# A change to a kernel

A Trainium2 kernel in raw Bass. Each change is traced through the code before it is run; then its result is given, and at the end why.

## The inputs

From the reference program:

~~~python
D_MODEL = 1024
BATCH = 1
SEQ = 512
DEPTH = 2
DEC_BATCH = 8
DEC_SEQ = 1
PAST_LEN = 4096
PAGE_SIZE = 128
N_ATT_LAYERS = (DEPTH + 1) // 2
N_CONV_LAYERS = DEPTH // 2
ATT_WIDTH = D_MODEL // 2
N_ATT_HEADS = 4
ATT_HD = ATT_WIDTH // (2 * N_ATT_HEADS)
Q_BLOCK = 128
N_BUCKETS = 32
MAX_DISTANCE = 128
RG_WIDTH = D_MODEL // 2
RG_BLOCKS = 8
RG_BD = RG_WIDTH // RG_BLOCKS
RG_CONV = 4
RG_C = 8.0
SC_WIDTH = D_MODEL
SC_CONV = 3
N_KEYS = 128
N_EXPERTS = N_KEYS * N_KEYS
PEER_HEADS = 8
PEER_KDIM = 256
PEER_TOPK = 16
PEER_BLOCK = 256
EPS = 1e-6
SPLIT_A = (ATT_WIDTH, 2 * ATT_WIDTH, 3 * ATT_WIDTH, 3 * ATT_WIDTH + RG_WIDTH)
IN_A_WIDTH = 3 * ATT_WIDTH + 2 * RG_WIDTH
kernel_name = "hybrid_diffattn_rglru_shortconv_peer_step"
~~~

The reference program's inputs, by name, type and shape:

~~~text
x_prompt: float32 [1, 512, 1024]
x_sample: float32 [8, 1, 1024]
cache_k: float32 [1, 320, 128, 4, 128]
cache_v: float32 [1, 320, 128, 4, 128]
page_table: int32 [8, 32]
state_rglru_h: float32 [1, 8, 512]
state_rglru_conv: float32 [1, 8, 3, 512]
state_sconv: float32 [1, 8, 2, 1024]
rel_bias: float32 [32, 4]
norm_mix: float32 [2, 1024]
norm_ffn: float32 [2, 1024]
norm_final: float32 [1024]
w_in_a: float32 [1, 1024, 2560]
w_out_a: float32 [1, 1024, 1024]
lambda_q1: float32 [1, 64]
lambda_k1: float32 [1, 64]
lambda_q2: float32 [1, 64]
lambda_k2: float32 [1, 64]
subln_g: float32 [1, 128]
rg_conv_w: float32 [1, 4, 512]
rg_conv_b: float32 [1, 512]
rg_wa: float32 [1, 8, 64, 64]
rg_ba: float32 [1, 512]
rg_wi: float32 [1, 8, 64, 64]
rg_bi: float32 [1, 512]
rg_lambda: float32 [1, 512]
w_in_c: float32 [1, 1024, 3072]
sc_conv_w: float32 [1, 3, 1024]
w_out_c: float32 [1, 1024, 1024]
peer_wq: float32 [2, 1024, 2048]
peer_keys: float32 [2, 8, 2, 128, 128]
peer_u: float32 [2, 16384, 1024]
peer_v: float32 [2, 16384, 1024]
~~~

## The kernel

This version passes the check below. Parts that the changes do not touch are left out, as marked.

~~~python
import math
from contextlib import ExitStack
import concourse.bass as bass
import numpy as np
from concourse import mybir
F32 = mybir.dt.float32
I32 = mybir.dt.int32
U32 = mybir.dt.uint32
ALU = mybir.AluOpType
ACT = mybir.ActivationFunctionType
AX = mybir.AxisListType
P = 128
D = 1024
KD = D // P
SEQ = 512
TILES = SEQ // P
DEC = 8
TOK = SEQ + DEC
HALF = TOK // 2
HEADS = 4
HD = 64
AW = 512
PAST = 4096
PAGES = PAST // P
NPHYS = 320
RB = 4
RGC = 4
SCC = 3
BUCKETS = 32
PH = 8
TOPK = 16
NKEY = 128
NEXP = NKEY * NKEY
HC = 2 * PH
SEL = PH * TOPK
EPS = 1e-6
LOW = -3.0e38
MASK = -1.0e30
LAM0 = 0.8 - 0.6 * math.exp(0.0)
BLK = 512
PG = 4
NG = PAGES // PG
GP = PG * P
SUB = GP // P
PSLOTS = 4
GSLOTS = 8
GBODY = 2 * GSLOTS
LAST = SEL // GBODY
GRP = 4
DT = 2
GT = TILES - DT
NCH = NEXP // P
RANGES = 4
CH = NCH // RANGES
CB = 4
OT = DT * P // CH
DP = DEC * PH
DK = DEC * SEL // P
DG = 2 * DK // GRP
PRM = dict(conv_w=0, conv_b=16, ba=20, bi=24, lam=28, subln=32, sconv=33)
NPRM = 33 + KD * SCC
def bucket(dist):
    exact = BUCKETS // 2
    n = np.maximum(dist, 0)
    nf = np.maximum(n, 1).astype(np.float32)
    far = exact + (np.log(nf / np.float32(exact)) / np.float32(math.log(128 / exact))
                   * np.float32(BUCKETS - exact)).astype(np.int32)
    return np.where(n < exact, n, np.minimum(far, BUCKETS - 1))
# ... lines 69 to 95 left out
    def __init__(self, eng, sem):
        self.eng, self.sem, self.n = eng, sem, 0
    def __call__(self, ins):
        self.n += 1
        ins.then_inc(self.sem, 1)
        self.eng.wait_ge(self.sem, self.n)
    def clear(self):
        self.eng.sem_clear(self.sem)
        self.n = 0
def wait_apart(eng, go, sem, value):
    eng.wait_ge(sem, value)
    eng.sem_inc(go, 1)
def rows(t):
    return P if t < TILES else DEC
def cols(t):
    return slice(t * P, t * P + rows(t))
def build(nc, ins, outs):
    with ExitStack() as ctx:
        program(nc, ins, outs, ctx)
def program(nc, ins, outs, ctx):
    def sb(name, shape, dt=F32):
        return ctx.enter_context(nc.sbuf_tensor(name, shape, dt))
    def sem(name):
        return ctx.enter_context(nc.semaphore(name))
# ... lines 120 to 123 left out
    ident = sb("ident", [P, P])
    ones = sb("ones", [P, P])
    rep = sb("rep", [DEC, P])
    small = sb("small", [P, 16 + 16 + DEC + P + 1])
# ... lines 128 to 132 left out
    AREA = 36860
    area = sb("area", [P, AREA])
    def at(off, *shape):
        n = math.prod(shape)
        assert off + n <= AREA, (off, shape)
        v = area[:, off:off + n]
        if len(shape) == 2:
            v = v.rearrange("p (a b) -> p a b", a=shape[0])
        elif len(shape) == 3:
            v = v.rearrange("p (a b c) -> p a b c", a=shape[0], b=shape[1])
        return v
# ... lines 144 to 196 left out
    i16f = at(25344, HC, TOPK)
    cand = at(25600, PH, 256)
    s16 = at(27648, PH, TOPK)
    c16 = area[:, 27776:27904].bitcast(U32)
    chi = area[:, 27904:28032].bitcast(U32)
# ... lines 202 to 206 left out
    e2s = at(28808, SEL)
    gsum = at(28800, PH)
    scd = area[0:DP, 24576:24576 + 2 * NKEY].rearrange("p (c n) -> p c n", c=2)
    pqd = at(35820, 2, PH, DP)
    e2o0 = [at(8192 + i * OT * P, OT, P) for i in range(2)]
    e1o0 = [at(10240 + i * OT * CH, OT, CH) for i in range(2)]
# ... lines 213 to 220 left out
    dix = area[:, 30584:30592].bitcast(I32)
    ddot = at(30592, PH)
    dcf = at(30600, PH)
    dw = at(30608, PH, DEC)
    G = [at(i * CH * DT * P, CH, DT * P) for i in range(2)]
    us = [at(16384 + i * D, KD, P) for i in range(4)]
# ... lines 227 to 229 left out
    ga = at(25088, 2, DT * P)
    cT = at(25600, 2, DT * P)
    ring = [at(30700 + i * D, D) for i in range(6)] + [hn[:, i, :] for i in range(2)]
    xrep = gain[:, :]
    ps = [ctx.enter_context(nc.psum_tensor(f"ps{i}", [P, 512], F32)) for i in range(8)]
# ... lines 235 to 243 left out
    aready, afree = sem("aready"), sem("afree")
# ... lines 245 to 261 left out
    scfree = sem("scfree")
    chosen = sem("chosen")
    expd = sem("expd")
    rland = [sem(f"rland{i}") for i in range(2)]
    rfree = sem("rfree")
    wqland = sem("wqland")
    efree = sem("efree")
    uland = [sem(f"uland{i}") for i in range(4)]
    vland = [sem(f"vland{i}") for i in range(2)]
    uready = sem("uready")
    gelud = sem("gelud")
    mulr = sem("mulr")
    vdn = sem("vdn")
    oready = sem("oready")
    gready = sem("gready")
    gevac = sem("gevac")
    ydone, yfree = sem("ydone"), sem("yfree")
    peerover = sem("peerover")
    dexs = sem("dexs")
    keyl = sem("keyl")
    dotd = sem("dotd")
    geld = sem("geld")
    decs = sem("decs")
    pqz = sem("pqz")
    queried = sem("queried")
    repd = sem("repd")
    peerd = sem("peerd")
    sconst = sem("sconst")
    meansq, rstd, dnorm = sem("meansq"), sem("rstd"), sem("dnorm")
    headq, headd = sem("headq"), sem("headd")
    lamq, lamd, hland = sem("lamq"), sem("lamd"), sem("hland")
    AST = (16, 48)
    block = ctx.enter_context(nc.Block())
    W_ORDER = [("w_in_a", j) for j in range(5)] + [("w_out_a", j) for j in range(2)] + \
              [("w_in_c", j) for j in (2, 3, 4, 5, 0, 1)] + [("w_out_c", j) for j in range(2)]
    A_QB = 2 * (TILES + 1) + 3 * (TILES + 1) + 2 * 2 * RB + 2 * TILES + DEC + 1
    A_PEER = 2 * (TILES + 1) + PH + 1 + HC // 4 * (2 * TILES - 1) + DT + 2
    A_CG = A_QB + 2 * HEADS + 2 * HEADS * TILES + 4 * RB + A_PEER + 2 * (TILES + 1) + 2 * KD
    A_BG = A_CG + 2 * KD
    GROUPS = GT * 2 * SEL // GRP + 2 * PH // GRP
    n_stores = [0]
    @block.sync
    def _(sp):
        for c, v in (("c_ident", ident[:, :]), ("c_sel", selb[:, :, :]), ("c_rep", rep[:, :]),
                     ("c_small", small[:, :]), ("prm", prm[:, :])):
            sp.dma_start(v, ins[c]).then_inc(consts, 16)
        for i, n in enumerate(("lambda_q1", "lambda_k1", "lambda_q2", "lambda_k2")):
            sp.dma_start(lamv[:, i, :], ins[n].broadcast_to([P, HD])).then_inc(consts, 16)
        sp.dma_start(h0s[:, :, :], ins["h0"]).then_inc(hland, 16)
        sp.dma_start(xd[:, :, :, 0:RGC - 1], ins["rgbuf"]).then_inc(hland, 16)
        x3 = ins["x_prompt"].rearrange("(t p) d -> p t d", p=P)
        sp.dma_start(xs[:, 0:TILES, :], x3).then_inc(xland, 16)
        sp.dma_start(xs[0:DEC, TILES, :], ins["x_sample"]).then_inc(xland, 16)
        for i in range(PG):
            sp.dma_start(pgi[i * (P // PG):(i + 1) * (P // PG), :],
                         ins["page_table"][i:i + 1, :].broadcast_to([P // PG, DEC * NG])).then_inc(ptl, 16)
        nblk = [0]
        def weight(k=1):
            for _ in range(k):
                n = nblk[0]
                name, j = W_ORDER[n]
                if n >= 2:
                    sp.wait_ge(wused, n - 1)
                sp.dma_start(wr[:, n % 2, :, :], ins[name][j]).then_inc(wland[n % 2], 16)
                nblk[0] += 1
        weight(5)
        for h in range(HEADS):
            sp.wait_ge(toepl, h + 1)
            sp.dma_start(ins["skew"][h], wide).then_inc(stored, 16)
            n_stores[0] += 1
            sp.wait_ge(stored, 16 * n_stores[0])
            n = SEQ + P - 1
            src = bass.AP(ins["skew"].tensor, h * P * n + P - 1, [[n - 1, P], [1, SEQ]])
            sp.dma_start(bias[:, h, :], src).then_inc(pt_, 16)
            sp.wait_ge(pt_, 16 * (h + 1))
        sp.wait_ge(rgst, 1)
        weight(2)
        def tables(l):
            sp.wait_ge(mixin, 5 + l)
            sp.wait_ge(tpost, 16 * (7 + l))
            sp.wait_ge(sconst, 16 * (8 + 2 * l))
            for j in range(4):
                sp.dma_start(wqs[j], ins[f"wq{l}"][j]).then_inc(wqland, 16)
            sp.wait_ge(chosen, (l + 1) * (TILES + 2))
            with sp.Fori(0, NCH // CB) as j:
                for c in range(CB):
                    wait_apart(sp, go, uready, j * CB + (l * NCH + c + 1))
                    sp.dma_start(us[c], ins[f"peer_ut{l}"][bass.ds(j * (CB * P) + c * P, P), :, :])\
                        .then_inc(uland[c], 16)
                    wait_apart(sp, go, vdn, j * CB + (l * NCH + c + 1))
                    sp.dma_start(vs[c % 2], ins[f"peer_v{l}"][bass.ds(j * (CB * P) + c * P, P), :])\
                        .then_inc(vland[c % 2], 16)
        tables(0)
        sp.wait_ge(peerover, 1)
        weight(6)
        weight(2)
        tables(1)
        assert nblk[0] == len(W_ORDER)
        y3 = outs["y_prompt"].rearrange("(t p) d -> p t d", p=P)
        for t in range(TILES + 1):
            sp.wait_ge(normed, 4 * (TILES + 1) + t + 1)
            dst = y3[:, t, :] if t < TILES else outs["y_sample"]
            sp.dma_start(dst, hn[0:rows(t), t, :]).then_inc(stored, 16)
            n_stores[0] += 1
        sp.wait_ge(stored, 16 * (n_stores[0]))
        sp.wait_ge(sconst, 16 * 10)
    @block.gpsimd
    def _(pool):
        pool.memset(ones[:, :], 1.0).then_inc(go, 1)
        pool.wait_ge(go, 1)
        def page_gathers(cache, g0):
            with pool.Fori(0, DEC) as b:
                pool.sem_clear(pool_s)
                for g in range(NG):
                    if g % PSLOTS == 0:
                        o = g % (2 * PSLOTS)
                        pool.tensor_copy(pgs[:, o:o + PSLOTS], pgi[:, bass.ds(b * NG + g, PSLOTS)]).then_inc(pool_s, 1)
                    wait_apart(pool, go, kfree, b * NG + (g0 + g + 1))
                    pool.wait_ge(pool_s, g // PSLOTS + 1)
                    o = g % (2 * PSLOTS)
                    pool.indirect_dma_start(pages[:, g % PSLOTS, :, :].rearrange("p a c -> p (a c)"), None, ins[cache],
                                            bass.IndirectOffsetOnAxis(ap=pgs[:, o:o + 1], axis=0))\
                        .then_inc(kland[g % PSLOTS], 16)
        pool.wait_ge(pgready, 1)
        page_gathers("cache_k", 0)
        page_gathers("cache_v", DEC * NG)
        def group(l, what, idx, half):
            for i in range(GRP):
                r = half * GRP + i
                pool.indirect_dma_start(ring[r], None, ins[what + str(l)],
                                        bass.IndirectOffsetOnAxis(ap=idx[:, i:i + 1], axis=0)).then_inc(rland[half], 16)
        def gathers(l, what, tile_ix, g0):
            with pool.Fori(0, LAST) as i:
                pool.sem_clear(pool_s)
                for n in range(GBODY // GRP):
                    if n % 2 == 0:
                        o = n // 2 * GSLOTS
                        pool.tensor_copy(ixs[:, o:o + GSLOTS], tile_ix[:, bass.ds(i * GBODY + o, GSLOTS)])\
                            .then_inc(pool_s, 1)
                    wait_apart(pool, go, rfree, i * (GBODY // GRP) + (g0 + n + 1))
                    pool.wait_ge(pool_s, n // 2 + 1)
                    group(l, what, ixs[:, n * GRP:(n + 1) * GRP], n % 2)
        for l in range(2):
            base = l * GROUPS
            pool.wait_ge(mixin, 5 + l)
            pool.memset(pqd, 0.0).then_inc(pqz, 1)
            pool.wait_ge(chosen, l * (TILES + 2) + 2)
            for n, what in enumerate(("peer_u", "peer_v")):
                for half in range(2):
                    pool.wait_ge(rfree, base + 2 * n + half + 1)
                    group(l, what, dix[:, half * GRP:(half + 1) * GRP], half)
            for t in reversed(range(GT)):
                pool.wait_ge(chosen, l * (TILES + 2) + (3 if t == GT - 1 else 6))
                g0 = base + DG + (GT - 1 - t) * 2 * SEL // GRP
                gathers(l, "peer_u", eix[:, t, :], g0)
                gathers(l, "peer_v", eix[:, t, :], g0 + SEL // GRP)
    @block.tensor
    def _(pe):
        na, nv, nb = [0], [0], [0]
        turns = [4, 0]
        def abank():
            g = na[0]
            na[0] += 1
            if g >= 4:
                pe.wait_ge(afree, g - 3)
            return ps[g % 4]
        def vbank():
            g = nv[0]
            nv[0] += 1
            k, since = turns
            if g - since >= k:
                pe.wait_ge(vfree, g - k + 1)
            return ps[4 + (g - since) % k]
        def take_turns(k):
            pe.wait_ge(vfree, nv[0])
            turns[:] = [k, nv[0]]
        def wblock():
            n = nb[0]
            nb[0] += 1
            pe.wait_ge(wland[n % 2], 16 * (n // 2 + 1))
            return wr[:, n % 2, :, :]
        def transposes(norm):
            for t in range(TILES + 1):
                r = rows(t)
                pe.wait_ge(normed, norm * (TILES + 1) + t + 1)
                for k0 in range(0, KD, 4):
                    b = abank()
                    for k in range(4):
                        m = pe.transpose(b[:, k * P:k * P + r], hn[0:r, t, (k0 + k) * P:(k0 + k + 1) * P],
                                         ident[0:r, 0:r])
                    m.then_inc(aready, 1)
        def natural(bank_of, ready, lhs):
            w = wblock()
            for t in range(TILES + 1):
                b = bank_of()
                for k in range(KD):
                    m = pe.matmul(b[0:rows(t), :], lhs[:, k, cols(t)], w[:, k, :], start=(k == 0), stop=(k == KD - 1))
                m.then_inc(ready, 1)
            pe.wait_ge(ready, (na if bank_of is abank else nv)[0])
            pe.sem_inc(wused, 1)
        def tlayout(bank_of, ready, counter):
            w = wblock()
            for c in range(BLK // P):
                for half in range(2):
                    b = bank_of()
                    for k in range(KD):
                        m = pe.matmul(b[:, 0:HALF], w[:, k, c * P:(c + 1) * P], hT[:, k, half * HALF:(half + 1) * HALF],
                                      start=(k == 0), stop=(k == KD - 1))
                    m.then_inc(ready, 1)
            pe.wait_ge(ready, counter[0])
            pe.sem_inc(wused, 1)
# ... lines 473 to 477 left out
        transposes(0)
        pe.wait_ge(afree, na[0])
        for _ in range(3):
            natural(abank, aready, hT)
        for _ in range(2):
            tlayout(abank, aready, na)
        pe.wait_ge(afree, na[0])
        for t in range(TILES):
            for part in range(2):
# ... lines 487 to 491 left out
        for b_ in range(DEC):
            b = abank()
            pe.matmul(b[:, :], selb[:, b_, :], z[0:DEC, TILES, 0:AW], start=True, stop=True).then_inc(aready, 1)
        pe.wait_ge(sconst, 16 * 6)
        b = abank()
        for i in range(SUB + 1):
            m = pe.matmul(b[:, i * HEADS:(i + 1) * HEADS], ohd[:, i, :], rbs, start=True, stop=True)
        m.then_inc(aready, 1)
        for h in range(HEADS):
            pe.wait_ge(acts, h + 1)
            for c0 in (0, 320):
                b = abank()
                pe.matmul(b[:, 0:min(320, SEQ + P - 1 - c0)], rbw, ohs[:, c0:min(c0 + 320, SEQ + P - 1)],
                          start=True, stop=True).then_inc(aready, 1)
        pe.wait_ge(mixin, 1)
        b = vbank()
        pe.transpose(b[0:64, 0:P], kq[:, 0:64], ident[:, :]).then_inc(vready, 1)
        pe.wait_ge(mixin, 2)
        b = vbank()
        pe.matmul(b[:, 0:64], ones[0:64, :], kq[0:64, 64:128], start=True, stop=True).then_inc(vready, 1)
        pe.wait_ge(mixin, 3)
        b = vbank()
        pe.matmul(b[:, 0:64], ones[:, :], kq[:, 0:64], start=True, stop=True).then_inc(vready, 1)
        take_turns(3)
        o = ps[7]
        def values(g):
            b_, j = divmod(g, NG)
            if j == 0:
                if b_:
                    pe.wait_ge(ofree, b_)
                pe.matmul(o[0:8, :], s[0:DEC, b_, PAGES, :], z[0:DEC, TILES, 2 * AW:3 * AW],
                          start=True, stop=False, skip_group_check=True)
            pe.wait_ge(kland[g % PSLOTS], 16 * ((DEC * NG + g) // PSLOTS + 1))
            for i in range(SUB):
                m = pe.matmul(o[0:8, :], s[:, b_, j * SUB + i, :], pages[:, g % PSLOTS, i, :],
                              start=False, stop=(j == NG - 1 and i == SUB - 1), skip_group_check=True)
            m.then_inc(kfree, 1)
            if j == NG - 1:
                pe.wait_ge(kfree, PSLOTS + DEC * NG + g + 1)
                pe.sem_inc(odone, 1)
        def logits(n):
            h, i = divmod(n, TILES)
            keys_n = (i + 1) * P
            for c in range(2):
                b = vbank()
                pe.matmul(b[:, 0:keys_n], qT[c * HD:(c + 1) * HD, h, i * P:(i + 1) * P],
                          kT[c * HD:(c + 1) * HD, h, 0:keys_n], start=True, stop=True).then_inc(vready, 1)
        blocks_n = HEADS * TILES
        each = DEC * NG // blocks_n
        logits(0)
        for n in range(blocks_n):
# ... lines 543 to 551 left out
            m.then_inc(aready, 1)
            pe.wait_ge(afree, na[0])
            b = abank()
            for kb in range(i + 1):
# ... lines 556 to 558 left out
            if i == TILES - 1:
                pe.wait_ge(asm_, h + 1)
                b = vbank()
                pe.matmul(b[:, :], ones[:, :], sq, start=True, stop=True).then_inc(vready, 1)
        pe.wait_ge(ofree, DEC)
        for b_ in range(DEC):
            for h in range(HEADS):
                m = pe.matmul(o[:, b_ * 8 + 2 * h:b_ * 8 + 2 * h + 2], obs[:, b_, h * P:(h + 1) * P],
                              ident[0:8, 2 * h:2 * h + 2], start=True, stop=True, skip_group_check=True)
        m.then_inc(odone, 1)
        take_turns(4)
        pe.wait_ge(mixin, 4)
        b = vbank()
        pe.matmul(b[:, 0:32], ones[:, :], kq[:, 32:64], start=True, stop=True).then_inc(vready, 1)
        pe.wait_ge(rgst, 1)
        pe.wait_ge(sconst, 16 * 8)
        for m_ in range(2):
            for c in range(RB):
                for half in range(2):
                    b = abank()
                    pe.matmul(b[:, 0:HALF], wab[:, m_, c, :], xc[:, c, half * HALF:(half + 1) * HALF],
                              start=True, stop=True).then_inc(aready, 1)
        pe.wait_ge(mixin, 5)
        for _ in range(2):
            natural(vbank, vready, cat)
        def peer(l, norm):
            transposes(norm)
            pe.wait_ge(afree, na[0])
            pe.wait_ge(wqland, 64 * (l + 1))
            pe.wait_ge(keyl, 16 * (l + 1))
            def queries(t):
                for g in range(HC // 4):
                    b = abank()
                    for c in range(4):
                        for k in range(KD):
                            m = pe.matmul(b[:, c * P:c * P + P], wqs[g][:, k, c * P:(c + 1) * P], hT[:, k, cols(t)],
                                          start=(k == 0), stop=(k == KD - 1))
                    m.then_inc(aready, 1)
                return na[0]
            def last_queries():
                for h in range(PH):
                    b = abank()
                    for c in range(2):
                        hc, n = 2 * h + c, P + DEC
                        for k in range(KD):
                            m = pe.matmul(b[:, c * n:(c + 1) * n], wqs[hc // 4][:, k, hc % 4 * P:(hc % 4 + 1) * P],
                                          hT[:, k, SEQ - P:TOK], start=(k == 0), stop=(k == KD - 1))
                    m.then_inc(aready, 1)
            def scores(slot, got):
                pe.wait_ge(afree, got)
                for g in range(HC // 4):
                    b = abank()
                    for c in range(4):
                        m = pe.matmul(b[:, c * P:(c + 1) * P], pq[:, slot, 4 * g + c, :],
                                      keys[:, 4 * g + c, :], start=True, stop=True)
                    m.then_inc(aready, 1)
            def turn(t):
                pe.wait_ge(chosen, l * (TILES + 2) + 4 + t)
                b = abank()
                for i, v in enumerate((e1f, e2s, coef)):
                    m = pe.transpose(b[:, i * P:(i + 1) * P], v, ident[:, :])
                m.then_inc(aready, 1)
            def gates(n, c, e2, e1):
                wait_apart(pe, go, oready, n + 1)
                wait_apart(pe, go, gevac, n + 1)
                for i in range(OT):
                    m = pe.matmul(ps[6 + c % 2][:, i * CH:(i + 1) * CH], e2[c % 2][:, i, :], e1[c % 2][:, i, :],
                                  start=True, stop=True)
                m.then_inc(gready, 1)
            last_queries()
            got = na[0]
            pe.wait_ge(afree, got)
            b = abank()
            for c in range(2):
                for h in range(PH):
                    m = pe.matmul(b[0:DP, c * P:(c + 1) * P], pqd[:, c, h, :], keys[:, 2 * h + c, :],
                                  start=(h == 0), stop=(h == PH - 1))
            m.then_inc(aready, 1)
            scores(0, got)
            pe.wait_ge(chosen, l * (TILES + 2) + 1)
            b = vbank()
            for i, shift in enumerate((ident[0:DP, :], kq[0:DP, 0:P])):
                m = pe.matmul(b[:, 0:2 * DK].rearrange("p (a k) -> p a k", a=2), shift,
                              e2f[0:DP, :, i * DK:(i + 1) * DK], start=(i == 0), stop=(i == 1))
            m.then_inc(vready, 1)
            q0 = queries(0)
            for c in range(2):
                b = abank()
                pe.matmul(b[:, :], rep[:, :], hn[0:DEC, TILES, c * 512:(c + 1) * 512], start=True, stop=True)\
                    .then_inc(aready, 1)
            q1 = queries(1)
            scores(1, q0)
            q2 = queries(2)
            pe.wait_ge(aready, na[0])
            pe.sem_inc(queried, 1)
            pe.wait_ge(decs, l + 1)
            b0, b1 = vbank(), vbank()
            for k in range(DK):
                if k % GRP == 0:
                    pe.wait_ge(rland[k // GRP], 64 * (l * (GROUPS // 2) + 2))
                for c, b in enumerate((b0, b1)):
                    m = pe.matmul(b[0:DEC, :], dw[:, k, :], ring[k][:, c * 512:(c + 1) * 512],
                                  start=(k == 0), stop=(k == DK - 1))
                if k % GRP == GRP - 1:
                    m.then_inc(rfree, 1)
            pe.wait_ge(rfree, l * GROUPS + DG + 2)
            pe.sem_inc(vready, 2)
            scores(0, q1)
            turn(0)
            pe.wait_ge(vfree, nv[0])
            for n in range(CH // 2):
                gates(l * NCH + n, n, e2o0, e1o0)
            scores(1, q2)
            turn(1)
            for n in range(CH // 2, CH):
                gates(l * NCH + n, n, e2o0, e1o0)
            pe.wait_ge(afree, na[0])
            pe.wait_ge(chosen, (l + 1) * (TILES + 2))
            for i in range(4):
                pe.matmul(ps[2 + i][:, :], ones[:, :], cT[:, :, :], start=True, stop=False, skip_group_check=True)
            def first(n, c):
                wait_apart(pe, go, gelud, n + 1)
                wait_apart(pe, go, uland[c], (n - c) * 4 + 16)
                for k in range(KD):
                    m = pe.matmul(ps[c % 2][:, 0:DT * P], us[c][:, k, :], hT[:, k, 0:DT * P],
                                  start=(k == 0), stop=(k == KD - 1))
                m.then_inc(uready, 1)
            def second(n, c):
                wait_apart(pe, go, mulr, n + 3)
                wait_apart(pe, go, vland[c % 2], (n - c) * 8 + 16 * (c // 2 + 1))
                for t in range(DT):
                    for h in range(2):
                        m = pe.matmul(ps[2 + 2 * t + h][:, :], cT[:, c % 2, t * P:(t + 1) * P],
                                      vs[c % 2][:, h * 512:(h + 1) * 512], start=False, stop=False, skip_group_check=True)
                m.then_inc(vdn, 1)
            first(l * NCH, 0)
            def chunks(j, r, more=True):
                for c in range(CB):
                    n = j * CB + (l * NCH + r * CH + c)
                    if more or c < CB - 1:
                        first(n + 1, (c + 1) % CB)
                    if r < RANGES - 1:
                        gates(n + CH, c, e2oh, e1oh)
                    second(n, c)
            for r in range(RANGES):
                with pe.Fori(0, CH // CB - (r == RANGES - 1)) as j:
                    chunks(j, r)
            chunks(CH // CB - 1, RANGES - 1, more=False)
            pe.wait_ge(vdn, (l + 1) * NCH + 2)
            pe.sem_inc(ydone, 1)
            pe.wait_ge(yfree, l + 1)
        peer(0, 1)
        transposes(2)
        pe.wait_ge(afree, na[0])
        for _ in range(2):
            tlayout(abank, aready, na)
        for _ in range(2):
            tlayout(vbank, vready, nv)
        for _ in range(2):
            tlayout(abank, aready, na)
        pe.wait_ge(mixin, 6)
        for _ in range(2):
            natural(vbank, vready, cat)
        peer(1, 3)
    @block.scalar
    def _(act):
        na = [0]
        step = Chain(act, act_s)
        def take():
            g = na[0]
            na[0] += 1
            act.wait_ge(aready, g + 1)
            return ps[g % 4]
        def roots(n):
            act.wait_ge(meansq, n + 1)
            v = st[:, 40:40 + TILES + 1]
            act.activation(v, v, ACT.Sqrt).then_inc(rstd, 1)
        def t_out(norm):
            roots(norm)
            for t in range(TILES + 1):
                r = rows(t)
                for k0 in range(0, KD, 4):
                    b = take()
                    act.copy(hT[:, k0:k0 + 4, cols(t)],
                             b[:, :].rearrange("p (k c) -> p k c", k=4)[:, :, 0:r]).then_inc(afree, 1)
        act.dma_start(gain[:, :], ins["gain0"].broadcast_to([P, D])).then_inc(gland, 16)
        act.sem_inc(gelud, 2)
        act.sem_inc(gevac, 2)
        act.wait_ge(lamq, 1)
        step(act.activation(st[:, 8:10], st[:, 8:10], ACT.Exp))
        act.activation(st[:, 24:28], st[:, 24:28], ACT.Exp).then_inc(lamd, 1)
        t_out(0)
        act.wait_ge(normed, TILES + 1)
        act.wait_ge(aready, na[0])
        for j in range(3):
            for t in range(TILES + 1):
                b = take()
                act.copy(z[0:rows(t), t, j * AW:(j + 1) * AW], b[0:rows(t), :]).then_inc(afree, 1)
        for j in range(2):
            for c in range(RB):
                b = take()
                if j == 0:
                    act.copy(xp[:, c, RGC - 1:RGC - 1 + HALF], b[:, 0:HALF]).then_inc(afree, 1)
                else:
                    act.copy(grT[:, c, 0:HALF], b[:, 0:HALF]).then_inc(afree, 1)
                b = take()
                if j == 0:
                    step(act.copy(xp[:, c, RGC - 1 + HALF:RGC - 1 + SEQ], b[:, 0:SEQ - HALF]))
                    act.copy(xd[:, c, :, RGC - 1], b[:, SEQ - HALF:HALF]).then_inc(afree, 1)
                else:
                    act.copy(grT[:, c, HALF:TOK], b[:, 0:HALF]).then_inc(afree, 1)
        act.wait_ge(afree, na[0])
        act.dma_start(ohd, ins["c_ohd"]).then_inc(sconst, 16)
        act.dma_start(rbs, ins["rel_bias"]).then_inc(sconst, 16)
        act.dma_start(rb0, ins["rel_bias"][0:1, :].broadcast_to([DEC, HEADS])).then_inc(sconst, 16)
        act.dma_start(ohs, ins["c_oh"]).then_inc(sconst, 16)
        act.dma_start(rbx[0:BUCKETS, :], ins["rel_bias"]).then_inc(sconst, 16)
# ... lines 776 to 792 left out
        for c in range(2):
# ... lines 794 to 797 left out
            else:
                m.then_inc(afree, 1)
        act.wait_ge(afree, na[0])
        act.wait_ge(sconst, 16 * 6)
        for h in range(HEADS):
            if h:
                act.wait_ge(aready, na[0])
            act.copy(rbw, rbx[:, h:h + 1].broadcast_to([BUCKETS + 1, P])).then_inc(acts, 1)
            if h:
# ... lines 807 to 811 left out
            act.copy(wide[:, 320:SEQ + P - 1], b[:, 0:SEQ + P - 1 - 320]).then_inc(afree, 1)
            act.wait_ge(afree, na[0])
            act.sem_inc(toepl, 1)
        act.wait_ge(kdone, 1)
        act.activation(s[:, :, :, :], s[:, :, :, :], ACT.Exp).then_inc(expd, 1)
        def exps(n):
            w, m = (n % TILES + 1) * P, AST[n % 2]
            for c in range(2):
                act.wait_ge(scored, 2 * n + c + 1)
                act.activation(lg[:, n % 2, c, 0:w], lg[:, n % 2, c, 0:w], ACT.Exp,
                               bias=st[:, m + c:m + c + 1], accum_out=st[:, m + 2 + c:m + 3 + c]).then_inc(expd, 1)
        exps(0)
        for n in range(HEADS * TILES):
            h, i = divmod(n, TILES)
            if n + 1 < HEADS * TILES:
                exps(n + 1)
            if n % 2 == 1:
                act.wait_ge(odone, n // 2 + 1)
                act.copy(obs[:, n // 2, :], ps[7][0:8, :]).then_inc(ofree, 1)
            b = take()
            act.copy(pT[:, 0:(i + 1) * P], b[:, 0:(i + 1) * P]).then_inc(afree, 1)
            b = take()
            step(act.copy(cat[:, h, i * P:(i + 1) * P], b[:, 0:P]))
            act.sem_inc(afree, 1)
            if i == TILES - 1:
                act.activation(sq, cat[:, h, 0:SEQ], ACT.Square).then_inc(asm_, 1)
                act.wait_ge(headq, h + 1)
                act.activation(rs, rs, ACT.Sqrt).then_inc(headd, 1)
        act.wait_ge(dnorm, 1)
        act.activation(kq[:, 64:96], kq[:, 64:96], ACT.Sqrt).then_inc(dnorm, 1)
        act.wait_ge(rgst, 1)
        act.dma_start(wab[:, 0, :, :], ins["wa_bd"]).then_inc(sconst, 16)
        act.dma_start(wab[:, 1, :, :], ins["wi_bd"]).then_inc(sconst, 16)
        for m_, dst in enumerate((gr_, gi_)):
            for c in range(RB):
                for half in range(2):
                    b = take()
                    o = PRM["ba" if m_ == 0 else "bi"] + c
                    act.activation(dst[:, c, half * HALF:(half + 1) * HALF], b[:, 0:HALF], ACT.Sigmoid,
                                   bias=prm[:, o:o + 1]).then_inc(afree, 1)
        act.wait_ge(afree, na[0])
        act.wait_ge(rgst, 2)
        for c in range(RB):
            step(act.activation(gr_[:, c, :], gr_[:, c, :], ACT.Tanh, scale=st[:, 4 + c:5 + c]))
        act.activation(gg[:, :, :], grT[:, :, :], ACT.Gelu_apprx_tanh).then_inc(asm_, 1)
        act.wait_ge(headq, HEADS + 1)
        act.activation(gr_[:, :, :], gr_[:, :, :], ACT.Sqrt, scale=4.0).then_inc(headd, 1)
        act.wait_ge(rgst, 3)
        act.dma_start(outs["hs"], hs[:, :, SEQ - 1:TOK]).then_inc(tpost, 16)
        act.dma_start(outs["rgp"], xp[:, :, SEQ:SEQ + RGC - 1]).then_inc(tpost, 16)
        act.dma_start(outs["rgs"], xd[:, :, :, 1:RGC]).then_inc(tpost, 16)
        act.wait_ge(tpost, 16 * 7)
        def peer(l, norm):
            act.wait_ge(mixin, 5 + l)
            act.dma_start(keys[:, :, :], ins[f"keys{l}"]).then_inc(keyl, 16)
            t_out(norm)
            def queries(slot):
                for g in range(HC // 4):
                    b = take()
                    act.copy(pq[:, slot, 4 * g:4 * g + 4, :], b[:, :].rearrange("p (a c) -> p a c", a=4)).then_inc(afree, 1)
            def last_queries():
                act.wait_ge(pqz, l + 1)
                for h in range(PH):
                    b = take()[:, 0:2 * (P + DEC)].rearrange("p (a c) -> p a c", a=2)
                    step(act.copy(pq[:, 0, 2 * h:2 * h + 2, :], b[:, :, 0:P]))
                    act.copy(pqd[:, :, h, h * DEC:(h + 1) * DEC], b[:, :, P:P + DEC]).then_inc(afree, 1)
            def scores(turns):
                if turns:
                    act.wait_ge(scfree, l * TILES + turns)
                for g in range(HC // 4):
                    b = take()
                    act.copy(sc[:, 4 * g:4 * g + 4, :], b[:, :].rearrange("p (a c) -> p a c", a=4)).then_inc(afree, 1)
                act.wait_ge(afree, na[0])
                act.sem_inc(peerd, 1)
            def exps(turns, r, nh):
                act.wait_ge(dexs, l * (TILES + 1) + turns + 1)
                act.activation(s16[0:r, 0:nh, :], s16[0:r, 0:nh, :], ACT.Exp).then_inc(geld, 1)
            def turn(t):
                b = take()
                step(act.copy(eT[:, :, t * P:(t + 1) * P], b[:, 0:3 * P].rearrange("p (a c) -> p a c", a=3)))
                act.sem_inc(afree, 1)
                act.sem_inc(efree, 1)
            def gates(n, c, G, tok):
                wait_apart(act, go, gready, n + 3)
                act.copy(G[:, :, bass.ds(tok, OT)],
                         ps[6 + c % 2][:, 0:OT * CH].rearrange("p (t e) -> p e t", t=OT)).then_inc(gevac, 1)
            last_queries()
            b = take()
            step(act.copy(scd, b[0:DP, 0:2 * P].rearrange("p (c n) -> p c n", c=2)))
            act.sem_inc(afree, 1)
            act.sem_inc(peerd, 1)
            scores(0)
            exps(0, DP, 1)
            queries(1)
            for c in range(2):
                b = take()
                act.copy(xrep[:, c * 512:(c + 1) * 512], b[:, :]).then_inc(afree, 1)
            act.wait_ge(afree, na[0])
            act.sem_inc(repd, 1)
            queries(0)
            exps(1, P, PH)
            scores(1)
            queries(1)
            act.wait_ge(dotd, l * (GT + 1) + 1)
            act.activation(ddot[:, :], ddot[:, :], ACT.Gelu_apprx_tanh).then_inc(acts, 1)
            exps(2, P, PH)
            scores(2)
            turn(0)
            for n in range(CH // 2):
                gates(l * NCH + n, n, G[0], n * OT)
            exps(3, P, PH)
            scores(3)
            turn(1)
            for n in range(CH // 2, CH):
                gates(l * NCH + n, n, G[0], n * OT)
            exps(4, P, PH)
            def gelu(n, c):
                wait_apart(act, go, uready, n + 5)
                wait_apart(act, go, mulr, n + 1)
                act.activation(ga[:, c % 2, :], ps[c % 2][:, 0:DT * P], ACT.Gelu_apprx_tanh).then_inc(gelud, 1)
            for r in range(RANGES):
                with act.Fori(0, CH // CB) as j:
                    for c in range(CB):
                        n = j * CB + (l * NCH + r * CH + c)
                        gelu(n, c)
                        if r < RANGES - 1:
                            gates(n + CH, c, G[(r + 1) % 2], j * (CB * OT) + c * OT)
                if r % 2 == 0:
                    act.wait_ge(dotd, l * (GT + 1) + r // 2 + 2)
                    act.activation(dots[:, :], dots[:, :], ACT.Gelu_apprx_tanh).then_inc(acts, 1)
        def next_gain(n):
            act.wait_ge(gused, n)
            act.dma_start(gain[:, :], ins[f"gain{n}"].broadcast_to([P, D])).then_inc(gland, 16)
        next_gain(1)
        peer(0, 1)
        next_gain(2)
        t_out(2)
        act.wait_ge(afree, na[0])
        act.dma_start(cxd[:, :, :, 0:SCC - 1], ins["sbuf0"]).then_inc(sconst, 16)
        for dst in (cgT, None, bgT):
            if dst is None:
                continue
            for j in range(2):
                for c in range(BLK // P):
                    for half in range(2):
                        b = take()
                        act.copy(dst[:, j * 4 + c, half * HALF:(half + 1) * HALF], b[:, 0:HALF]).then_inc(afree, 1)
        act.wait_ge(rgst, 4)
        act.dma_start(outs["scp"], cxp[:, :, SEQ:SEQ + SCC - 1]).then_inc(sconst, 16)
        act.wait_ge(sconst, 160)
        act.dma_start(outs["scs"], cxd[:, :, :, 1:SCC]).then_inc(tpost, 16)
        act.wait_ge(tpost, 16 * 8)
        next_gain(3)
        peer(1, 3)
        next_gain(4)
        roots(4)
    @block.vector
    def _(dve):
        step = Chain(dve, dve_s)
        nv, nn = [0], [0]
        turns = [4, 0]
        def take():
            g = nv[0]
            nv[0] += 1
            dve.wait_ge(vready, g + 1)
            k, since = turns
            return ps[4 + (g - since) % k]
        def norm():
            n = nn[0]
            nn[0] += 1
            dve.wait_ge(gland, 16 * (n + 1))
            for t in range(TILES + 1):
                r = rows(t)
                step(dve.tensor_tensor_reduce(hn[0:r, t, :], xs[0:r, t, :], xs[0:r, t, :], 1.0 / D, EPS,
                                              ALU.mult, ALU.add, st[0:r, 40 + t:41 + t]))
            dve.sem_inc(meansq, 1)
            dve.wait_ge(rstd, n + 1)
            step(dve.reciprocal(st[:, 40:40 + TILES + 1], st[:, 40:40 + TILES + 1]))
            for t in range(TILES + 1):
                r = rows(t)
                dve.scalar_tensor_tensor(hn[0:r, t, :], xs[0:r, t, :], st[0:r, 40 + t:41 + t], gain[0:r, :], ALU.mult, ALU.mult)\
                    .then_inc(normed, 1)
                dve.wait_ge(normed, n * (TILES + 1) + t + 1)
            dve.sem_inc(gused, 1)
        def add_out():
            for j in range(2):
                for t in range(TILES + 1):
                    r = rows(t)
                    b = take()
                    x = xs[0:r, t, j * BLK:(j + 1) * BLK]
                    dve.tensor_tensor(x, x, b[0:r, :], ALU.add).then_inc(vfree, 1)
            dve.wait_ge(vfree, nv[0])
# ... lines 1004 to 1083 left out
        def logits(n):
            h, i = divmod(n, TILES)
            w, m = (i + 1) * P, AST[n % 2]
            for c in range(2):
                b = take()
                dve.tensor_tensor(lg[:, n % 2, c, 0:w], b[:, 0:w], bias[:, h, (TILES - 1 - i) * P:SEQ], ALU.add)\
                    .then_inc(vfree, 1)
            for c in range(2):
                dve.wait_ge(vfree, nv[0] - 1 + c)
                dve.tensor_reduce(st[:, m + c:m + c + 1], lg[:, n % 2, c, 0:w], AX.X, ALU.max, negate=True)\
                    .then_inc(scored, 1)
        dve.wait_ge(pt_, 16 * HEADS)
# ... lines 1096 to 1116 left out
        dve.wait_ge(odone, DEC + 1)
        o2 = ps[7][:, 0:64].rearrange("p (a c) -> p a c", c=2)
        step(dve.scalar_tensor_tensor(kq[:, 0:32], o2[:, :, 1], st[:, 11:12], kq[:, 0:32], ALU.mult, ALU.mult))
        step(dve.tensor_tensor(kq[:, 128:160], o2[:, :, 0], kq[:, 128:160], ALU.mult))
# ... lines 1121 to 1180 left out
        def choose(r, nh, sc, wait_places, beside=()):
# ... lines 1182 to 1202 left out
            top16(2 * nh, lambda i: sc[0:r, i, :], lambda i: v16[0:r, i, :], lambda i: i16[0:r, i, :])
            if nh == PH:
                dve.sem_inc(scfree, 1)
            dve.tensor_copy(i16f[0:r, 0:2 * nh, :], i16[0:r, 0:2 * nh, :]).then_inc(dve_s, 1)
# ... lines 1207 to 1241 left out
        def gates(r, nh, dst):
            v, g = s16[0:r, 0:nh, :], gsum[0:r, 0:nh]
            step(dve.tensor_reduce(g, v, AX.X, ALU.add))
            step(dve.reciprocal(g, g))
            step(dve.tensor_tensor(dst, v, g.unsqueeze(2).broadcast_to([r, nh, TOPK]), ALU.mult))
# ... lines 1247 to 1259 left out
        def peer(l):
            norm()
            step.clear()
            dve.wait_ge(peerd, l * (TILES + 1) + 1)
            choose(DP, 1, scd, lambda: None)
            dve.wait_ge(geld, l * (TILES + 1) + 1)
            gates(DP, 1, e2f[0:DP, 1, 0:TOPK].unsqueeze(1))
            dve.sem_inc(chosen, 1)
            b = take()
            step(dve.tensor_copy(dex[:, :], b[:, 0:2 * DK]))
            dve.sem_inc(vfree, 1)
            step(dve.tensor_copy(dix[:, :], dex[:, 0:DK]))
            dve.sem_inc(chosen, 1)
            def tile(turns, beside=()):
                step.clear()
                dve.wait_ge(peerd, l * (TILES + 1) + turns + 1)
                choose(P, PH, sc, lambda: dve.wait_ge(efree, 1 + l * DT + (turns > 2) + (turns > 3)), beside)
                dve.wait_ge(geld, l * (TILES + 1) + turns + 1)
                gates(P, PH, coef.rearrange("p (h k) -> p h k", h=PH))
            def keep(t):
                step(dve.tensor_copy(gt[:, t, :], coef))
                step(dve.tensor_copy(eix[:, t, :], e2f[:, 0, :]))
            tile(1)
            keep(1)
            dve.sem_inc(chosen, 1)
            dve.wait_ge(repd, l + 1)
            for k in range(DK):
# ... lines 1287 to 1297 left out
            tile(2)
            dve.sem_inc(chosen, 1)
            for c in range(2):
                b = take()
# ... lines 1302 to 1304 left out
            def group(n, wait):
                def work():
                    if wait:
                        dve.wait_ge(efree, 1 + l * DT + n * OT // P + 1)
                        dve.wait_ge(queried, l + 1)
                    onehots(l * NCH + n, n, e2o0, e1o0, 0, n * OT)
                return work
            half = CH // 2
            tile(3, [group(n, n == 0) for n in range(half)])
            dve.sem_inc(chosen, 1)
            tile(4, [group(n, n == half) for n in range(half, CH)])
            keep(0)
            step(dve.memset(cT[:, :, :], 0.0))
            dve.sem_inc(chosen, 1)
            for r in range(RANGES):
                t, values = TILES - 1 - r // 2, r % 2 == 1
# ... lines 1321 to 1326 left out
                with dve.Fori(0, CH // CB) as j:
# ... lines 1328 to 1330 left out
                    for c in range(CB):
                        n = j * CB + (l * NCH + r * CH + c)
                        wait_apart(dve, go, gelud, n + 3)
                        wait_apart(dve, go, vdn, n + 1)
                        dve.tensor_tensor(cT[:, c % 2, :], ga[:, c % 2, :],
                                          G[r % 2][:, bass.ds(j * CB + c, 1), :].rearrange("p a t -> p (a t)"), ALU.mult)\
                            .then_inc(mulr, 1)
# ... lines 1338 to 1364 left out
            for t in range(DT):
                for h in range(2):
                    x = xs[:, t, h * 512:(h + 1) * 512]
                    step(dve.tensor_tensor(x, x, ps[2 + 2 * t + h][:, :], ALU.add))
            dve.sem_inc(yfree, 1)
            dve.sem_inc(peerover, 1)
# ... lines 1371 to 1397 left out
def blocks(w, first=0, n=None):
    return np.ascontiguousarray(w.reshape(KD, P, -1, BLK).transpose(2, 1, 0, 3))
def chan(a, nb):
    a = a.reshape(*a.shape[:-1], nb, P)
    return np.ascontiguousarray(np.moveaxis(a, (-1, -2), (0, 1)))
def blockdiag(w):
    out = np.zeros((P, RB, P), w.dtype)
    h = P // 2
    for c in range(RB):
        out[:h, c, :h] = w[2 * c]
        out[h:, c, h:] = w[2 * c + 1]
    return out
OUTS = {"y_prompt": [SEQ, D], "y_sample": [DEC, D], "k_prompt": [SEQ, AW], "v_prompt": [SEQ, AW],
        "k_sample": [DEC, AW], "v_sample": [DEC, AW], "hs": [P, RB, DEC + 1], "rgp": [P, RB, RGC - 1],
        "rgs": [P, RB, DEC, RGC - 1], "scp": [P, KD, SCC - 1], "scs": [P, KD, DEC, SCC - 1]}
def kernel(**a):
# ... lines 1414 to 1445 left out
    f["c_mask"] = np.full((1, HEADS), MASK, np.float32)
    nc = bacc.Bacc("TRN2", target_bir_lowering=False, num_devices=1)
    arrays, ins, outs = {}, {}, {}
    for name, v in f.items():
        v = np.ascontiguousarray(v)
        arrays[name + "_in"] = v
        ins[name] = nc.dram_tensor(name + "_in", v.shape, mybir.dt.from_np(v.dtype), kind="ExternalInput").ap()
    ins["skew"] = nc.dram_tensor("skew", [HEADS, P, SEQ + P - 1], F32).ap()
    for name, shape in OUTS.items():
        outs[name] = nc.dram_tensor(name, shape, F32, kind="ExternalOutput").ap()
    build(nc, ins, outs)
    r = run_bass_kernel_spmd(nc, [arrays], core_ids=[0]).results[0]
    def back(v):
        v = np.moveaxis(v, (0, 1), (-1, -2))
        return np.ascontiguousarray(v.reshape(*v.shape[:-2], -1))
# ... lines 1461 to 1468 left out
~~~

## The check

Each version is built for the chip and then run in the instruction-level simulator with its race detector on. The run must end, and the outputs must be finite and agree with the reference within bounds. A version can fail by a data race, a semaphore race, a deadlock, NaN or inf, wrong values, a read of memory that it has not written, or a refusal by the build. The simulator fills memory that was never written with NaN and refuses most reads of bytes that still belong to an earlier tile. The race detector takes semaphore waits and drains, with what follows from them, as order. Queue order serves between TensorE's matmuls and transposes, except in the row-tile case below; on another engine it does not order a compute instruction's write after an earlier compute instruction's read, whatever the distance. It also counts as data races, when nothing orders them, two engines on one PSUM bank and 32-partition quadrant, reads included; two matmuls from different row tiles of one tiling mode into one bank and quadrant; and two Pool instructions in which different Q7 cores both read or both write the same 16 partitions, the cores being counted from each operand's start partition. A wait on an engine's compute instruction covers its earlier compute instructions. Most reads of SBUF or PSUM bytes last written under another tensor's name are refused, padding included.

## Change 1, to the kernel above

~~~diff
--- before.py
+++ after.py
@@ -342,7 +342,7 @@
             sp.wait_ge(sconst, 16 * (8 + 2 * l))
             for j in range(4):
                 sp.dma_start(wqs[j], ins[f"wq{l}"][j]).then_inc(wqland, 16)
-            sp.wait_ge(chosen, (l + 1) * (TILES + 2))
+            sp.wait_ge(peerd, (l + 1) * (TILES + 1))
             with sp.Fori(0, NCH // CB) as j:
                 for c in range(CB):
                     wait_apart(sp, go, uready, j * CB + (l * NCH + c + 1))
@@ -672,10 +672,6 @@
             turn(1)
             for n in range(CH // 2, CH):
                 gates(l * NCH + n, n, e2o0, e1o0)
-            pe.wait_ge(afree, na[0])
-            pe.wait_ge(chosen, (l + 1) * (TILES + 2))
-            for i in range(4):
-                pe.matmul(ps[2 + i][:, :], ones[:, :], cT[:, :, :], start=True, stop=False, skip_group_check=True)
             def first(n, c):
                 wait_apart(pe, go, gelud, n + 1)
                 wait_apart(pe, go, uland[c], (n - c) * 4 + 16)
@@ -691,7 +687,11 @@
                         m = pe.matmul(ps[2 + 2 * t + h][:, :], cT[:, c % 2, t * P:(t + 1) * P],
                                       vs[c % 2][:, h * 512:(h + 1) * 512], start=False, stop=False, skip_group_check=True)
                 m.then_inc(vdn, 1)
+            pe.wait_ge(afree, na[0])
             first(l * NCH, 0)
+            pe.wait_ge(chosen, (l + 1) * (TILES + 2))
+            for i in range(4):
+                pe.matmul(ps[2 + i][:, :], ones[:, :], cT[:, :, :], start=True, stop=False, skip_group_check=True)
             def chunks(j, r, more=True):
                 for c in range(CB):
                     n = j * CB + (l * NCH + r * CH + c)
@@ -908,12 +908,12 @@
                 act.copy(xrep[:, c * 512:(c + 1) * 512], b[:, :]).then_inc(afree, 1)
             act.wait_ge(afree, na[0])
             act.sem_inc(repd, 1)
+            exps(1, P, PH)
             queries(0)
-            exps(1, P, PH)
             scores(1)
-            queries(1)
             act.wait_ge(dotd, l * (GT + 1) + 1)
             act.activation(ddot[:, :], ddot[:, :], ACT.Gelu_apprx_tanh).then_inc(acts, 1)
+            queries(1)
             exps(2, P, PH)
             scores(2)
             turn(0)
~~~

### Trace

1. Hunks in order.
   - Sync `tables`: `chosen >= (l+1)*6` becomes `peerd >= (l+1)*5`, ahead of the `us` and `vs` loads.
   - PE: the wait on `chosen` and the four seed matmuls into ps2..ps5 go below `first(l*NCH, 0)`, which writes ps0. The `afree` wait stays in front of both.
   - ACT: `exps(1)` goes ahead of `queries(0)`, and `queries(1)` goes behind the gelu of `ddot`.

2. What does `peerd >= 5` promise? ACT gives one increment after `scd` and one in each of scores(0..3), so five per layer. The fifth follows `act.wait_ge(afree, na[0])`. All copies out of the last score banks are complete by then, and so are the matmuls reading `pq` and `keys`. Layer 1 waits for 10. The count agrees.

3. Which bytes are now written earlier? `us` spans words 16384..20479, 1024 per slot. The printed occupants do not touch it: G is 0..16383, `e2o0` 8192..10239, `e1o0` 10240..10751, `scd` begins at 24576. The placements of `pq`, `sc`, `keys`, `wqs` and `vs` are left out. `pq` has 2*16*128 = 4096 words, and if it lies there its last reader is closed by step 2. `vs` also loads early through its `vdn` credit. An overlap of `vs` or `us` with `sc`, which DVE still reads in tile(4), cannot be shown from printed lines.

4. Do the loads start properly? For l=0, c=0 sync waits `uready >= 1`, and the ACT threshold n+5 implies four starting credits, whose lines are left out. For l=1 it waits 129 against 4+128 = 132. These counts are unchanged and monotonic, so no different increment meets a wait.

5. Is PE's early `first` safe in PSUM? `pe.wait_ge(afree, na[0])` comes just before it, so ACT has emptied ps0..ps3. It writes columns 0..255 of ps0. DVE's `take()` gives ps4 onward and `gates` uses ps6 and ps7. The matmul has start at k=0, so its group begins cleanly. The seeds stay behind `chosen`, after DVE's stepped memset of `cT`, so their source is written.

6. Can `first` hang? It wants `gelud >= l*128+1`, covered by the credit of 2 plus earlier work, and `uland[0] >= l*512+16`. Sync supplies that after ACT's scores(3), which needs no `first`. No cycle.

7. Does the early `uready` let ACT run ahead? gelu(0,0) waits `uready >= 5` and may now write `ga` slot 0, words 25088..25343, before DVE reaches the last `chosen`. ACT has passed exps(4), so `dexs` is at its fifth count. `i16f` begins at 25344, which is slot 1, not slot 0. Slot 1 needs first(1), issued after PE's `chosen` wait. `cand` and `cT` at 25600 are not written by gelu. Whether `v16` or `i16` lies in 25088..25343 is left out; `i16` feeds `i16f` early in `choose`, before the candidates. No conflict is shown.

8. DVE's product waits `gelud >= n+3`, so gelu(0) still closes it, and its `cT` write follows the memset. second(0) comes after the seeds in PE order, which the Trainium skill's tensor page supports: matmuls start and complete in program order.

9. Does `exps(1)` ahead of `queries(0)` deadlock? It wants the second `dexs`, from tile(1), which needs the second `peerd`, already given by scores(0). DVE's preceding `take()` needs a PE matmul placed after scores(0) and before queries(0). PE's later banks stall meanwhile, but tile(1) shows no dependence on them. `geld` then releases its gates.

10. Does the later `queries(1)` deadlock? ACT's scores(1) frees the four banks, so PE can finish queries(2) and raise `queried` without ACT copying. PE then waits for `decs`. `ddot` depends on `repd`, already raised, and on pool gathers; its inner lines are left out. ACT then runs gelu, and the queries(1) copies free the banks for scores(0,q1). Bank order matches PE issue: queries(1), scores(1), queries(2). `pq` slot 1 is overwritten after ACT has taken the scores(1) banks, so its reader is done.

11. Weighing: the printed waits and counts close. The riskiest new accesses are the early `us`/`vs` loads, ordered by the fifth `peerd`, and `ga` slot 0, ordered by the fifth `dexs`. A data race through a hidden overlay is the leading alternative. The forecast is a pass.

Verdict before the run: it passes the check (chance of passing: 69 in 100).

### Result

The version failed with a data race.

~~~text
RaceCondition: Single-core race (core 0)
WRITE(area) without proper synchronization with prior op READ(area) which is PE instruction #1779, but this WRITE is only synchronized with PE instructions through #1775.
Prior Instruction I-3637 :  PE Matmult out=[dt.float32@ps5_set:[[512, 128], [1, 512]]] in=[dt.float32@area_set+25600:[[36860, 128], [1, 512]], dt.float32@ones_set:[[128, 128], [1, 128]]] start_tensor_calc=True stop_tensor_calc=False tile_size=(128, 128) tile_position=(0, 0) 
Current Instruction I-10639 : DVE TensorTensor out=[dt.float32@area_set+25600:[[36860, 128], [1, 256]]] in=[dt.float32@area_set+25088:[[36860, 128], [1, 256]], dt.float32@area_set:R[DVE_tmp_10644][[36860, 128], [1, 256]]] op=AluOpType.mult  update:S[mulr]++1
~~~

## Trying a fix

The write is DVE's product into `cT` slot 0 (`area` word 25600). The prior read is PE #1779, the fourth seed matmul, into ps5, with `cT` as its moving operand. DVE is ordered only through #1775, consistent with the eighth matmul of `first(l * NCH, 0)`, four before it. For the first product `gelud >= n + 3` reaches PE only through that matmul's `uready`, and `vdn >= n + 1` is apparently met by starting credit. Moving `first` above the seeds therefore removed the read-to-write order on which step 8 relied. Slot 1 is safe, since `first(n + 1, 1)` follows the seeds. A repair can let DVE wait for the last seed in each layer. A separate semaphore does this without altering the `vdn` or `uready` counts, and keeps `first` early.

~~~diff
--- before.py
+++ after.py
@@ -288,4 +288,5 @@
     peerd = sem("peerd")
     sconst = sem("sconst")
+    seeded = sem("seeded")
     meansq, rstd, dnorm = sem("meansq"), sem("rstd"), sem("dnorm")
     headq, headd = sem("headq"), sem("headd")
@@ -692,5 +693,6 @@
             pe.wait_ge(chosen, (l + 1) * (TILES + 2))
             for i in range(4):
-                pe.matmul(ps[2 + i][:, :], ones[:, :], cT[:, :, :], start=True, stop=False, skip_group_check=True)
+                m = pe.matmul(ps[2 + i][:, :], ones[:, :], cT[:, :, :], start=True, stop=False, skip_group_check=True)
+            m.then_inc(seeded, 1)
             def chunks(j, r, more=True):
                 for c in range(CB):
@@ -1317,4 +1319,5 @@
             step(dve.memset(cT[:, :, :], 0.0))
             dve.sem_inc(chosen, 1)
+            dve.wait_ge(seeded, l + 1)
             for r in range(RANGES):
                 t, values = TILES - 1 - r // 2, r % 2 == 1
~~~

The last seed raises `seeded` once per layer, and a wait on it covers the three before it, so every later DVE write of `cT` follows the reads. DVE raises `chosen` before it waits, and `first` needs no later DVE work, so no cycle forms. The second increment follows the first on PE. The early loads and the first gelu were already reached without a report. One more semaphore and a hidden layer 1 overlay remain the risks; a pass is likely. Chance of passing: 87 in 100.

The patched version passed the check.

The pass confirms that one `seeded` increment per layer orders the seeds' reads before DVE's products; it was not run on a chip. The patch cures the fault and keeps all four hunks of the change. DVE waits ahead of the whole range loop, left-out lines included, although only the product that overwrites `cT` needs the seeds. A wait directly before that product would be the narrower place.

## Why change 1 failed

The deciding rule is the check's: a wait on an engine's compute instruction covers its earlier compute instructions, not later ones. Before the change the seeds preceded `first(l * NCH, 0)`, so the chain from `uready` through `gelud` covered them too.

The Trainium skill's overview says that engines run in parallel and synchronize only through semaphores. A chip is therefore exposed: gelu(0) can be finished before `chosen`, and DVE may overwrite the zeros under the seeds, adding finite garbage to ps2..ps5 (not run).

The trace in hindsight. Step 8 went wrong: "gelu(0) still closes it, and its `cT` write follows the memset". It checked DVE's write against DVE's own memset, and second(0) against the seeds, but not against the seeds' read of `cT`.

Listing the readers of words 25600..26111 and walking `mulr` back through `gelud` and `uready` to first(0) would have shown the gap. Step 5 had noted that the seeds' source is written, and stopped there without asking who overwrites it next. Step 7 saw ACT running ahead but followed only `ga`.

Step 11's "The printed waits and counts close" was therefore false. It ranked the early loads and `ga` as the riskiest accesses and suspected a hidden overlay, whereas the pair stands in printed lines. The patched version's pass shows no fault in those early accesses. The counts in steps 2, 4, 6, 9 and 10 hold on recounting, the four `uready` credits being inferred.

To carry over. When an instruction that raises a semaphore is moved ahead of others on its engine, list what those others read and write, and check every wait on that semaphore, through other engines too, that had covered them by coming later.
